# A change to a kernel

A Trainium2 kernel in raw Bass. Each change is traced through the code before it is run; then its result is given, and at the end why.

## The inputs

From the reference program:

~~~python
D_MODEL = 1024
BATCH = 1
SEQ = 256
DEPTH = 2
DEC_BATCH = 8
DEC_SEQ = 8
PAST_LEN = 2048
PAGE_SIZE = 128
GLA_HEADS = 4
GLA_DK = 64
GLA_DV = 128
GLA_RANK = 16
GLA_TAU = 16.0
GLA_CHUNK = 64
SB_HEADS = 4
SB_DIM = 64
SB_BLOCK = 128
SB_BIAS_INIT = -8.0
CONV_CH = 256
CONV_WIDTH = 31
D_FF = 2816
EPS = 1e-6
GLA_QK = GLA_HEADS * GLA_DK
GLA_V = GLA_HEADS * GLA_DV
SB_W = SB_HEADS * SB_DIM
MIX_WIDTH = GLA_V + SB_W + CONV_CH
IN_SIZES = (GLA_QK, GLA_QK, GLA_V, GLA_V, GLA_RANK, SB_W, SB_W, SB_W, 2 * CONV_CH)
IN_COLS = sum(IN_SIZES)
kernel_name = "hymba_gla_stickbreak_conformer_macaron_step"
_drawn_inputs = setup_inputs
def setup_inputs(seed: int = 0) -> dict:
    key = jax.random.key(seed)
    keys = jax.random.split(key, 32)
    f32 = jnp.float32
    nrm = lambda i, shape, scale: jax.random.normal(keys[i], shape, f32) * scale
    gain = lambda i, shape: 1.0 + 0.02 * jax.random.normal(keys[i], shape, f32)
    n_pages = PAST_LEN // PAGE_SIZE
    n_used = DEC_BATCH * n_pages
    n_pool = n_used + (n_used + 3) // 4
    page_table = jax.random.permutation(keys[4], n_pool)[:n_used].reshape(DEC_BATCH, n_pages).astype(jnp.int32)
    L, D, F = DEPTH, D_MODEL, D_FF
    return {
        'x_prompt': nrm(0, (BATCH, SEQ, D), 1.0),
        'x_sample': nrm(1, (DEC_BATCH, DEC_SEQ, D), 1.0),
        'cache_sb_k': nrm(2, (L, n_pool, PAGE_SIZE, SB_HEADS, SB_DIM), 1.0),
        'cache_sb_v': nrm(3, (L, n_pool, PAGE_SIZE, SB_HEADS, SB_DIM), 1.0),
        'page_table': page_table,
        'state_gla': nrm(5, (L, DEC_BATCH, GLA_HEADS, GLA_DK, GLA_DV), 1.0),
        'state_conv': nrm(6, (L, DEC_BATCH, CONV_WIDTH - 1, CONV_CH), 0.5),
        'ffn1_norm_pre': gain(7, (L, D)),
        'ffn1_norm_post': gain(8, (L, D)),
        'ffn1_w_gate': nrm(9, (L, D, F), D ** -0.5),
        'ffn1_w_up': nrm(10, (L, D, F), D ** -0.5),
        'ffn1_w_down': nrm(11, (L, F, D), F ** -0.5),
        'mix_norm_pre': gain(12, (L, D)),
        'mix_norm_post': gain(13, (L, D)),
        'w_in': nrm(14, (L, D, IN_COLS), D ** -0.5),
        'gla_w_a2': nrm(15, (L, GLA_RANK, GLA_QK), GLA_RANK ** -0.5),
        'gla_b_a': nrm(16, (L, GLA_QK), 0.1),
        'gla_norm': gain(17, (L, GLA_V)),
        'sb_bias': SB_BIAS_INIT + nrm(28, (L, SB_HEADS), 0.1),
        'conv_w': nrm(18, (L, CONV_WIDTH, CONV_CH), CONV_WIDTH ** -0.5),
        'conv_b': nrm(19, (L, CONV_CH), 0.02),
        'conv_norm_g': gain(20, (L, CONV_CH)),
        'conv_norm_b': nrm(21, (L, CONV_CH), 0.02),
        'w_out': nrm(22, (L, MIX_WIDTH, D), MIX_WIDTH ** -0.5),
        'ffn2_norm_pre': gain(23, (L, D)),
        'ffn2_norm_post': gain(24, (L, D)),
        'ffn2_w_gate': nrm(25, (L, D, F), D ** -0.5),
        'ffn2_w_up': nrm(26, (L, D, F), D ** -0.5),
        'ffn2_w_down': nrm(27, (L, F, D), F ** -0.5),
    }
def setup_inputs(seed=0):
    import zlib
    import numpy as np
    out = dict(_drawn_inputs(seed))
    spreads = {}
    factors = {'ffn1_norm_post': 2.881,
     'gla_norm': 14.361,
     'sb_bias': 8.0,
     'conv_norm_g': 16.857,
     'conv_norm_b': 16.859,
     'ffn2_norm_pre': 3.912,
     'ffn2_norm_post': 16.243,
     'mix_norm_post': 3.111}
    for name, (base, spread) in spreads.items():
        noise = np.random.default_rng([zlib.crc32(name.encode()), seed]).standard_normal(out[name].shape)
        drawn = base * np.exp(spread * noise) if base else spread * noise
        out[name] = __import__('jax').numpy.asarray(drawn.astype(out[name].dtype))
    for name, factor in factors.items():
        out[name] = (out[name] * factor).astype(out[name].dtype)
    return out
~~~

## The kernel

This version passes the check below. Parts that the changes do not touch are left out, as marked.

~~~python
from contextlib import ExitStack
import numpy as np
import concourse.bass as bass
from concourse import mybir
ALU = mybir.AluOpType
ACT = mybir.ActivationFunctionType
F32 = mybir.dt.float32
F32R = mybir.dt.float32r
U8 = mybir.dt.uint8
I32 = mybir.dt.int32
P = 128
D = 1024
# ... lines 13 to 56 left out
    parts, at, n = [], {}, 0
# ... lines 58 to 61 left out
        at[name] = (n, n + a.shape[1])
# ... lines 63 to 79 left out
    put("head_of", (qhead[:, None] == np.arange(H)[None, :]).astype(np.float32))
    put("batch_of", (b[:, None] == np.arange(DB)[None, :]).astype(np.float32))
    put("eps", np.full((P, 1), EPS))
    level = np.zeros((P, 8, P), np.uint8)
    level[:, 0] = np.eye(P)
    for n_, w in enumerate(LEVELS):
        s, q = i[:, None], i[None, :]
        level[:, n_ + 1] = (s // (2 * w) == q // (2 * w)) & (s % (2 * w) < w) & (q % (2 * w) >= w)
    return np.concatenate(parts, 1), at, level.reshape(P, 8 * P)
CONST, AT, LEVEL = constants()
SEMAPHORES = """
ident_loaded const_loaded pages_loaded x_loaded0 x_loaded1 x_stored x_turned x_placed pre_loaded pre_turned pre_placed par_loaded row_loaded state_loaded state_out conv_out
w_loaded0 w_loaded1 w_loaded2 w_loaded3 w_loaded4 w_loaded5 w_loaded6 w_loaded7 w_hi w_lo w_used act_step dve_step par_turned par_placed
par_ready sq_ready sx_done x_mean gate_r gt_ready r_ready h_hi h_lo v_turned v_placed x_ready gate_act gate_up gu_hi gu_lo f_ready
fsq_ready ss_done post_mean zin_act zin_dve glu_ready cleared cst_turned cst_placed rs_turned rs_placed sk_turned sk_placed
cso_turned cso_placed loga_pre loga_x loga_neg loga_l b_ready qk_d qk_e qk_ready qk_used att_done rect_done gates_ready khat_d khat_e khat_ready
knat_turned knat_ready knm_ready s1_prod st_prod s1_ready s2_ready st_done o_prod o_sq o_mean o_r o_read o_done
conv_packed conv_y conv_mean conv_d conv_v conv_var conv_r conv_n conv_done
bq_ready qb_ready pz_prod pz_neg pz_l pz_sp pz_cum pz_lw pz_w po_done
zn_prod zn_neg zn_l zn_lw wn_ready wn_turned wn_placed
kz_loaded ks_loaded0 ks_loaded1 kp_loaded0 kp_loaded1 vs_loaded0 vs_loaded1 vp_loaded0 vp_loaded1 kt_turned kt_copied kt_used
z_placed z_l lw_ready w_ready wt_turned wt_placed v_used po_prod oq_placed oq_turned so_done mix_hi mix_lo y_turned y_placed
"""
def per_layer():
    n = dict(state_loaded=64, state_out=112, conv_out=48, cst_turned=1, cst_placed=4, rs_turned=1, rs_placed=2, cleared=9, zin_act=6,
             zin_dve=NIN - 6, glu_ready=2, loga_pre=1, loga_x=2, loga_neg=1, loga_l=1, b_ready=2, qk_d=7, qk_e=7, qk_ready=7, qk_used=12,
             att_done=20, rect_done=6, gates_ready=1, khat_d=2, khat_e=4, khat_ready=2, knat_turned=1, knat_ready=2, knm_ready=1,
             s1_prod=1, s1_ready=1, s2_ready=2, st_prod=4, st_done=16, o_prod=4, o_sq=4, o_mean=4, o_r=4, o_read=4, o_done=4, conv_packed=2,
             conv_y=1, conv_mean=1, conv_d=2, conv_v=2, conv_var=1, conv_r=1, conv_n=2, conv_done=2, bq_ready=1, qb_ready=4, pz_prod=1,
             pz_neg=3, pz_l=3, pz_sp=3, pz_cum=1, pz_lw=3, pz_w=3, po_prod=1, po_done=1, zn_prod=1, zn_neg=1, zn_l=1, zn_lw=1,
             wn_ready=1, wn_turned=1, wn_placed=1, sk_turned=1, sk_placed=2, cso_turned=1, cso_placed=2, v_turned=6, v_placed=18,
             kz_loaded=256, ks_loaded0=448, ks_loaded1=448, kp_loaded0=448, kp_loaded1=448, vs_loaded0=512, vs_loaded1=512, vp_loaded0=512, vp_loaded1=512,
             kt_turned=64, kt_copied=64, kt_used=16, z_placed=ITS, z_l=ITS, lw_ready=ITS, w_ready=ITS, wt_turned=ITS,
             wt_placed=ITS, v_used=ITS, oq_placed=2, oq_turned=2, so_done=8, mix_hi=8, mix_lo=8)
    return n
def level_parts(n_):
    return n_ + 1 + min(n_ + 1, 4)
def level_copies(n_):
    return 2 * (min(n_ + 1, 6) + min(n_ + 1, 4))
def zin_done(at, m):
    if m < 13:
        return at("zin_dve", m + 1)
    return at("zin_act", m - 12) if m < 19 else at("zin_dve", m - 5)
def slots():
    slot = []
    for l in range(L):
        other = 4 * (l % 2)
        attn = 4 - other
        slot += [(u + other) % SLOTS for u in range(U_FFN)]
        slot += [attn + m if m < 4 else other + (m - 4) % 4 for m in range(NIN)]
        slot += [other + (n + 3) % 4 if n < 4 else attn + n - 4 for n in range(KD)]
        slot += [(u + other) % SLOTS for u in range(U_FFN)]
    return slot
SLOT = slots()
TURN = [SLOT[:u].count(SLOT[u]) for u in range(len(SLOT))]
# ... lines 135 to 145 stand in the diff
        self.eng, self.own, self.count, self.last = eng, own, {}, None
    def __call__(self, ins, sem=None):
        sem = self.own if sem is None else sem
        ins.then_inc(sem, 1)
        self.count[sem.name] = self.count.get(sem.name, 0) + 1
        self.last = (sem, self.count[sem.name])
        return ins
    def settle(self):
        self.eng.wait_ge(*self.last)
def tiles_of(u):
    v = u % U_END
    v = v - U_FFN2 if v >= U_FFN2 else v
    return DOWN[(v - 2 * FT) % 3][1] if 2 * FT <= v < U_FFN else KD
def build(nc, ins, outs):
    stack = ExitStack()
    top = [nc.sbuf_base + 31 & ~31]
    def sb(name, shape, dt=F32, at=None):
        size = int(np.prod(shape[1:])) * (1 if dt == U8 else 4)
        size = size + 31 & ~31
        where = top[0] if at is None else at[0]
        if at is None:
            top[0] += size
        else:
            at[0] += size
        return nc.alloc_sbuf_tensor_at(name, shape, dt, offset=where)
    const = sb("const", [P, CONST.shape[1]])
    level = sb("level", [P, 8, P], U8)
    xT = sb("xT", [P, KD, T])
    raw_at = top[0]
    raw = sb("raw", [P, SLOTS, 8, P])
    w_l = sb("w_l", [P, SLOTS, 8, P], F32R, at=[raw_at])
    w_at = top[0]
    w_h = sb("w_h", [P, SLOTS, 8, P], F32R)
    h_at = top[0]
    hh = sb("hh", [P, KD, T], F32R)
    hl = sb("hl", [P, KD, T], F32R)
    h_end = top[0]
    fT = sb("fT", [P, KD, T])
    sq_at = top[0]
    sq = sb("sq", [P, 2, T])
    ss_at = top[0]
    ss = sb("ss", [P, T])
    sx = sb("sx", [P, T])
    rs = sb("rs", [P, T])
    rln = sb("rln", [P, T])
    rsT = sb("rsT", [P, NT])
    ht_at = top[0]
    ht = sb("ht", [P, 2, T])
    par_all = sb("par_all", [P, L, NPAR])
    sbb_all = sb("sbb_all", [P, L, H])
    wa2_all = sb("wa2_all", [16, L, 256])
    pages = sb("pages", [1, DB * PAGES], I32)
    base = top[0]
    a = [base]
    guh = sb("guh", [P, FT, T], F32R, a)
# ... lines 201 to 278 left out
    with nc.Block() as block:
        @block.sync
        def _(sp_):
# ... lines 282 to 305 left out
            for l in range(L):
                U = l * U_END
                def at(name, n):
                    return sm[name], l * per[name] + n
# ... lines 310 to 322 left out
                def values(it):
                    page_ids(sp_, ids, it, (0, 1))
                    for b in (0, 1):
                        if it == 0:
                            sp_.wait_ge(*at("kt_turned", 60))
                        elif it == 1:
                            sp_.wait_ge(*at("kt_used", 15))
                        else:
                            sp_.wait_ge(*at("v_used", it - 1))
                        for n in range(4):
                            sp_.dma_start(heads(vpg[l][it % 2][:, b, n, :]), page(sp_, ids[4 * b + n], ins["cache_sb_v"], l)).then_inc(sm[f"vs_loaded{it % 2}"], 16)
# ... lines 334 to 345 left out
                for it in range(3):
                    values(it)
                    load(U + U_OUT + it, ins["w_out"], l, 0, it * P)
                load(U + U_OUT + 3, ins["w_out"], l, 0, 3 * P)
                for it in range(3, ITS):
                    values(it)
# ... lines 352 to 364 left out
        def _(pool):
# ... lines 366 to 370 left out
            for l in range(L):
                U = l * U_END
                def at(name, n):
                    return sm[name], l * per[name] + n
# ... lines 375 to 384 left out
                def values(it):
                    page_ids(pool, ids, it, (2, 3))
                    for i, b in enumerate((2, 3)):
                        if it == 0:
                            pool.wait_ge(*at("kt_turned", 64))
                        elif it == 1:
                            pool.wait_ge(*at("kt_used", 16))
                        else:
                            pool.wait_ge(*at("v_used", it - 1))
                        for n in range(4):
                            pool.dma_start(heads(vpg[l][it % 2][:, b, n, :]), page(pool, ids[4 * i + n], ins["cache_sb_v"], l)).then_inc(sm[f"vp_loaded{it % 2}"], 16)
# ... lines 396 to 443 left out
                for it in range(ITS):
                    values(it)
# ... lines 446 to 453 left out
        def _(pe):
# ... lines 455 to 566 left out
            for l in range(L):
# ... lines 568 to 570 left out
                def at(name, n):
                    return sm[name], l * per[name] + n
# ... lines 573 to 731 left out
                        pe.wait_ge(*at("rect_done", 6))
                    pe.matmul(bank[7][:, 0:256], wTn[:, g, :], svn[:, 2, :], start=True, stop=False, skip_group_check=True)
                def values(it):
                    pe.wait_ge(*at("wt_placed", it + 1))
                    pe.wait_ge(*at(f"vs_loaded{it % 2}", 128 * (it // 2 + 1)))
                    pe.wait_ge(*at(f"vp_loaded{it % 2}", 128 * (it // 2 + 1)))
                    for j in range(4):
                        for b in range(G):
                            last = pe.matmul(bank[7][32 * b:32 * b + 32, 0:256], wT[:, it, j, 32 * b:32 * b + 32],
                                             vpg[l][it % 2][:, b, j, :], start=False, stop=(j == 3 and it % 4 == 3), skip_group_check=True)
                    last.then_inc(sm["v_used"], 1)
                entry(U + U_IN, M1, [in_bank(m) for m in range(4)])
                for m in range(4, NIN):
                    u, out = U + U_IN + m, in_bank(m)[:, 0:T]
                    if m < 7:
                        if m == 4:
                            keys_early_copied(l, l)
                        unit(u, out, hh, hl)
                        if m == 4:
                            x_mean(M1, bank[7])
                        if m == 6:
                            turn_state()
                        continue
                    h, last_h = TURNS[m][0], TURNS[m][-1]
                    if h < 2 * ITS:
                        turn_keys(h, (0, 1))
                    if 0 < h <= 2 * ITS:
                        scores(h - 1)
                    if m == 8:
                        new_scores()
                    if 14 <= m < 18:
                        level_sample(m - 14)
                    if m == 22:
                        turn_khat()
                    pe.wait_ge(*zin_done(at, m - 7 if m < 9 else m - 2))
                    if h == last_h:
                        unit(u, out, hh, hl, part=range(4))
                    else:
                        unit(u, out, hh, hl, part=range(3))
                        turn_keys(h, (2, 3))
                        unit(u, out, hh, hl, part=range(3, 5))
                        turn_keys(last_h, (0, 1))
                        unit(u, out, hh, hl, part=range(5, 6))
                        scores(h)
                        unit(u, out, hh, hl, part=range(6, 7))
                    if last_h < 2 * ITS:
                        turn_keys(last_h, (2, 3))
                    if m == 9:
                        log_gates()
                    if m == 11:
                        turn_rows()
                        new_weights()
                    if m == 12:
                        turn_conv()
                    if 13 <= m < 21:
# ... lines 787 to 795 stand in the diff
                def gla_outputs(pair):
                    def mm(h, cols, lhs, rhs, first=False, end=False):
                        return pe.matmul(bank[O_BANK[h % 2]][:, cols], lhs, rhs, start=first, stop=end, skip_group_check=True)
                    vh = [slice(h * DV, (h + 1) * DV) for h in range(H)]
                    for h in pair:
# ... lines 801 to 806 stand in the diff
                    for b in range(DB):
                        c = slice(TP + DT * b, TP + DT * b + DT)
                        for h in pair:
                            r, p_ = head(h)
                            last = mm(h, c, st[r, b, p_, :], qt[r, 0, p_, c], end=(b == DB - 1))
                            if b == DB - 1:
                                last.then_inc(sm["o_prod"], 1)
                def gla_means(pair):
                    for h in pair:
                        pe.wait_ge(*at("o_sq", h + 1))
                        pe.matmul(bank[MEAN_BANK[h]][:, 0:T], cst_("mean_dv"), osq[:, h, :], start=True, stop=True).then_inc(sm["o_mean"], 1)
                def outputs(g):
                    pe.wait_ge(*at("oq_placed", g + 1))
                    for p_ in range(2):
                        last = pe.transpose(bank[7][:, 256 + p_ * P:256 + (p_ + 1) * P], oq[:, p_ * P:(p_ + 1) * P], cst_("ident"))
                    last.then_inc(sm["oq_turned"], 1)
                def out_part(first, stop):
                    for i in range(first, stop):
                        k = MIX_ORDER[i]
                        pe.wait_ge(*at("mix_lo", i + 1))
                        for n in range(4):
                            u = U + U_OUT + n
                            if i == 0:
                                pe.wait_ge(sm["w_lo"], u + 1)
                            pe.matmul(bank[n][:, 0:T], w_h[:, SLOT[u], k, :], hh[:, k, :], start=(i == 0), stop=False)
                            pe.matmul(bank[n][:, 0:T], w_h[:, SLOT[u], k, :], hl[:, k, :], start=False, stop=False)
                            last = pe.matmul(bank[n][:, 0:T], w_l[:, SLOT[u], k, :], hh[:, k, :], start=False, stop=(i == KD - 1))
                            if i == KD - 1:
                                last.then_inc(sm["w_used"], 1)
                def pz_products(h):
                    r, p_ = head(h)
                    pe.matmul(bank[h % 2][:, p_ * P:(p_ + 1) * P], ks[r, p_, P:TP], qs[r, p_, P:TP], start=True, stop=True)
                    return pe.matmul(bank[2 + h % 2][:, p_ * TP:(p_ + 1) * TP], ks[r, p_, 0:P], qs[r, p_, 0:TP], start=True, stop=True)
                pe.wait_ge(*at("kt_copied", 64))
                pe.wait_ge(*zin_done(at, NIN - 2))
                pz_products(0)
                pe.wait_ge(*zin_done(at, NIN - 1))
                for h in range(1, H):
                    last = pz_products(h)
                last.then_inc(sm["pz_prod"], 1)
                pe.wait_ge(*at("knat_ready", 2))
                pe.wait_ge(*at("wt_placed", 3))
                for ch in range(2):
                    for h in range(H):
                        r, p_ = head(h)
# ... lines 852 to 859 stand in the diff
                values(2)
                pe.wait_ge(*at("pz_neg", 3))
                pe.wait_ge(*at("wt_placed", 4))
                gla_means((0, 1))
                for n in range(3):
                    pe.wait_ge(*at("pz_sp", n + 1))
                    pe.matmul(bank[n][:, :], cst_("from_here"), ps_t[:, n, :], start=True, stop=(n == 0), skip_group_check=True)
                for p_ in range(2):
                    o = bank[1 + p_][:, :].rearrange("p (h t) -> p h t", h=2)[:, :, P:TP]
                    later = ps_t[:, 0, 2 * P * p_:2 * P * (p_ + 1)].rearrange("p (h t) -> p h t", h=2)
                    last = pe.matmul(o, cst_("ones"), later, start=False, stop=True, skip_group_check=True)
                last.then_inc(sm["pz_cum"], 1)
                values(3)
                pe.wait_ge(*at("o_read", 2))
                gla_outputs((2, 3))
                turn_weights(4)
                outputs(0)
                pe.wait_ge(*at("pz_w", 3))
                for h in range(H):
                    r, p_ = head(h)
                    c0 = p_ * TP
                    pe.matmul(bank[3][r, c0:c0 + TP], svn[:, 0, h * DK:(h + 1) * DK],
                              ps_z[:, 1 + p_, (h % 2) * TP:(h % 2 + 1) * TP], start=True, stop=False, skip_group_check=True)
                    last = pe.matmul(bank[3][r, c0 + P:c0 + TP], svn[:, 1, h * DK:(h + 1) * DK],
                                     ps_z[:, 0, h * P:(h + 1) * P], start=False, stop=True, skip_group_check=True)
                last.then_inc(sm["po_prod"], 1)
                gla_means((2, 3))
                pe.wait_ge(*at("po_done", 1))
                pe.wait_ge(*at("conv_y", 1))
                for c in range(2):
                    last = pe.matmul(bank[3][:, 0:T], cst_("mean_ch"), yT[:, c, :], start=(c == 0), stop=(c == 1))
                last.then_inc(sm["conv_mean"], 1)
                new_values(1)
                values(4)
                pe.wait_ge(*at("knm_ready", 1))
                for b in range(DB):
                    if b == 2:
                        pe.wait_ge(*at("conv_d", 2))
                    if b == 4:
                        pe.wait_ge(*at("o_r", 4))
                    for h in range(H):
                        r, p_ = head(h)
                        c0 = (b % 2) * 256 + p_ * DV
                        last = pe.matmul(bank[S_BANK[b // 2]][r, c0:c0 + DV], knm[:, b, h * DK:(h + 1) * DK],
                                         gv[0:TS, 2, h * DV:(h + 1) * DV], start=True, stop=True)
                    if b % 2:
                        last.then_inc(sm["st_prod"], 1)
                turn_weights(5)
                values(5)
                pe.wait_ge(*at("conv_v", 2))
                pe.wait_ge(*at("wt_placed", 6))
                for c in range(2):
                    last = pe.matmul(bank[5][:, 0:T], cst_("mean_ch"), csq[:, c, :], start=(c == 0), stop=(c == 1))
                last.then_inc(sm["conv_var"], 1)
# ... lines 914 to 917 left out
                values(6)
                out_part(2, 4)
                turn_weights(7)
                values(7)
# ... lines 922 to 940 left out
        def _(act):
# ... lines 942 to 1025 left out
            for l in range(L):
                U = l * U_END
                M1 = 3 * l + 1
                def at(name, n):
                    return sm[name], l * per[name] + n
# ... lines 1031 to 1070 left out
                            A(nsa(att[c0:c0 + w, 0:2, h2::2, c0 + w:c0 + 2 * w].rearrange("p n h t -> p (n h) t"),
                                  bank[6 + h2][c0:c0 + w, 0:4 * w].rearrange("p (a t) -> p a t", a=4), ACT.Copy), sm["rect_done"])
                def copy_keys(h, batches):
                    if h in KEYS_EARLY[l]:
                        return
                    for b in batches:
                        act.wait_ge(*at("kt_turned", 4 * h + b + 1))
                        if h >= 2:
                            act.wait_ge(*at("kt_used", h - 1))
                        A(nsa(kT[l][:, h % 2, b].rearrange("p a c -> p (a c)"), bank[2 + b % 2][:, :], ACT.Copy), sm["kt_copied"])
                def place_scores(it):
                    act.wait_ge(*at("kt_used", 2 * it + 2))
                    if it == 0:
                        act.wait_ge(*at("bq_ready", 1))
                    else:
                        act.wait_ge(*at("lw_ready", it))
                    A(nsa(z_[:, it, :], bank[4][:, :], ACT.Identity, bias=bq[:, :]))
                    A(nsa(t_[:, :], bank[4][:, :], ACT.Abs, bias=bq[:, :]), sm["z_placed"])
                def softplus(it):
                    A.settle()
                    A(nsa(t_[:, :], t_[:, :], ACT.Exp, scale=-1.0))
                    A.settle()
                    A(nsa(t_[:, :], t_[:, :], ACT.Ln, bias=1.0), sm["z_l"])
                def weights(it):
                    act.wait_ge(*at("lw_ready", it + 1))
                    A(nsa(z_[:, it, :], z_[:, it, :], ACT.Exp), sm["w_ready"])
                def place_weights(it):
                    act.wait_ge(*at("wt_turned", it + 1))
                    A(nsa(wT[:, it].rearrange("p n c -> p (n c)"), bank[5][:, :], ACT.Copy), sm["wt_placed"])
                place_state()
                hi(U + U_IN + 8)
                for m in range(7, NIN):
                    what = UNITS_IN[m][0]
                    for h in TURNS[m]:
                        if h < 2 * ITS:
                            copy_keys(h, (0, 1))
                        if m == 7:
                            place_queries()
                        if h >= 2 and h % 2 == 0:
                            place_scores(h // 2 - 1)
                        if h == TURNS[m][0]:
                            hi(U + U_IN + m + 2)
                        if h < 2 * ITS:
                            copy_keys(h, (2, 3))
                        if m == 7:
                            act.wait_ge(*at("zin_dve", 6))
                            A(nsa(fT[:, 4, :], fT[:, 4, :], ACT.Sigmoid), sm["glu_ready"])
                        if m == 8:
                            act.wait_ge(*at("zin_dve", 8))
                            A(nsa(fT[:, 5, :], fT[:, 5, :], ACT.Sigmoid), sm["glu_ready"])
                            exp_ln()
                            act.wait_ge(*at("zn_neg", 1))
                            A(nsa(tn[:, :, :], tn[:, :, :], ACT.Exp))
                            A.settle()
# ... lines 1125 to 1131 stand in the diff
                        for p_ in range(2):
                            A(nsa(dd[:, 0, p_, :], bank[6 + p_][:, 0:T], ACT.Identity, bias=par("gla_b_a", p_)), sm["loga_x"])
                    if m == 10:
                        act.wait_ge(*at("zn_lw", 1))
                        A(nsa(zn[:, :, :], zn[:, :, :], ACT.Exp), sm["wn_ready"])
                        act.wait_ge(*at("loga_neg", 1))
                        A(nsa(dd[:, 1], dd[:, 1], ACT.Exp))
                        A.settle()
                        A(nsa(dd[:, 1], dd[:, 1], ACT.Ln, bias=1.0), sm["loga_l"])
                    if m == 11:
                        act.wait_ge(*at("wn_turned", 1))
                        act.wait_ge(*at("cleared", 7))
                        A(nsa(wTn[0:TS, :, :].rearrange("p g c -> p (g c)"), bank[6][0:TS, 0:256], ACT.Copy), sm["wn_placed"])
                        act.wait_ge(*at("sk_turned", 1))
                        A(nsa(skn[:, 0:2, :], bank[7][:, :].rearrange("p (n c) -> p n c", n=2), ACT.Copy), sm["sk_placed"])
                        A(nsa(skn[0:TS, 2, :], bank[6][0:TS, 256:512], ACT.Copy), sm["sk_placed"])
                    if m == 12:
                        decays(1)
                        act.wait_ge(*at("cso_turned", 1))
                        A(nsa(cso[0:4 * HALO, 0:2, :], bank[7][0:4 * HALO, :].rearrange("p (g c) -> p g c", g=2), ACT.Copy), sm["cso_placed"])
                        A(nsa(cso_p[0:HALO, :], bank[6][0:HALO, 0:256], ACT.Copy), sm["cso_placed"])
                        decays(2)
                    if 13 <= m < 18:
                        decays(m - 10)
                    if m == 20:
                        act.wait_ge(*at("khat_d", 2))
                        A(nsa(dd[:, 0], dd[:, 0], ACT.Exp, scale=1.0 / 16), sm["khat_e"])
                        A(nsa(dd[:, 1], bb[:, :, :], ACT.Exp, scale=1.0 / 16), sm["khat_e"])
                        A(nsa(aend[:, :, 0:2], bb[:, :, P - 1:TP:P], ACT.Exp, scale=1.0 / 16), sm["khat_e"])
                        A(nsa(aend[:, :, 2:10], bb[:, :, TP + DT - 1:T:DT], ACT.Exp, scale=1.0 / 16), sm["khat_e"])
                    if m in (19, 20):
                        place_rects(m - 13)
                    if 14 <= m < 20:
# ... lines 1165 to 1172 stand in the diff
                act.wait_ge(*at("knat_turned", 1))
                act.wait_ge(sm["w_used"], U + U_IN + NIN)
                A(nsa(kn[:, 0:2, :], bank[6][:, :].rearrange("p (n c) -> p n c", n=2), ACT.Copy), sm["knat_ready"])
                A(nsa(kn[0:TS, 2, :], bank[4][0:TS, 0:256], ACT.Copy), sm["knat_ready"])
                act.wait_ge(*at("s1_prod", 1))
                A(nsa(s1[:, :, :].rearrange("p a v -> p (a v)"), bank[5][:, 0:256], ACT.Copy), sm["s1_ready"])
                def squares(pair):
                    for h in pair:
                        act.wait_ge(*at("o_prod", h + 1))
                        A(nsa(osq[:, h, :], bank[O_BANK[h % 2]][:, 0:T], ACT.Square), sm["o_sq"])
                def norms(pair):
                    for h in pair:
                        act.wait_ge(*at("o_mean", h + 1))
                        rsqrt(bank[MEAN_BANK[h]][:, 0:T], osq[:, h, :], rln[:, :], sm["o_r"])
                        A.settle()
                def mix_hi(tiles):
                    for j in tiles:
                        A(nsa(hh[:, j, 0:T], fT[:, j, :], ACT.Copy), sm["mix_hi"])
                for n in range(3):
                    act.wait_ge(*at("pz_neg", n + 1))
                    A(nsa(ps_t[:, n, :], ps_t[:, n, :], ACT.Exp))
                    A.settle()
                    A(nsa(ps_t[:, n, :], ps_t[:, n, :], ACT.Ln, bias=1.0), sm["pz_l"])
                squares((0, 1))
                place_weights(3)
                norms((0, 1))
                act.wait_ge(*at("zin_dve", NIN - 6))
                A(nsa(gate, gate, ACT.Silu), sm["gates_ready"])
                exp_ln()
                for n in range(3):
                    act.wait_ge(*at("pz_lw", n + 1))
                    A(nsa(ps_z[:, n, :], ps_z[:, n, :], ACT.Exp), sm["pz_w"])
                hi(U + U_OUT + 2)
                squares((2, 3))
                place_weights(4)
                act.wait_ge(*at("po_prod", 1))
                A(nsa(fT[:, 4:6, 0:TP], bank[3][:, :].rearrange("p (a t) -> p a t", a=2), ACT.Copy), sm["po_done"])
                hi(U + U_OUT + 3)
                norms((2, 3))
                for i in range(2):
                    act.wait_ge(*at("o_done", i + 1))
                    mix_hi(MIX_ORDER[i:i + 1])
                for c in range(2):
                    act.wait_ge(*at("conv_d", c + 1))
                    A(nsa(csq[:, c, :], yT[:, c, :], ACT.Square), sm["conv_v"])
                place_weights(5)
                act.wait_ge(*at("conv_var", 1))
                rsqrt(bank[5][:, 0:T], rs[:, :], rln[:, :], sm["conv_r"])
                for i in range(2, 4):
                    act.wait_ge(*at("o_done", i + 1))
                    mix_hi(MIX_ORDER[i:i + 1])
                place_weights(6)
                act.wait_ge(*at("conv_n", 2))
                for c in range(2):
# ... lines 1227 to 1248 left out
        def _(dve):
# ... lines 1250 to 1366 left out
            for l in range(L):
# ... lines 1368 to 1370 left out
                def at(name, n):
                    return sm[name], l * per[name] + n
# ... lines 1373 to 1428 left out
                def log_weights(it):
                    z, s = z_[:, it, :], s_[it % 2]
                    dve.wait_ge(*at("z_l", it + 1))
                    V(dve.scalar_tensor_tensor(t_[:, :], z, 0.0, t_[:, :], ALU.max, ALU.add))
                    V.settle()
                    later = sn[:, it // 4, 0:1] if it % 4 == 0 else s_[1 - it % 2][:, 0:1]
                    V(dve.tensor_tensor_scan(s[:, ::-1], cst_("ones", cols=1).to_broadcast([P, 512]), t_[:, ::-1], later, ALU.mult, ALU.add))
                    V.settle()
                    V(dve.tensor_tensor(z, z, s[:, :], ALU.subtract), sm["lw_ready"])
# ... lines 1438 to 1445 left out
                for m in range(7, NIN):
# ... lines 1447 to 1453 left out
                            dve.wait_ge(*at("glu_ready", c + 1))
                            V(dve.tensor_tensor(ext[:, c, HALO:HALO + TP], yT[:, c, 0:TP], fT[:, 4 + c, 0:TP], ALU.mult))
                            V(dve.tensor_tensor(ext[:, c, HALO + TP:].rearrange("p (b t) -> p b t", b=DB)[:, :, HALO:],
                                                yT[:, c, TP:T].rearrange("p (b t) -> p b t", b=DB),
                                                fT[:, 4 + c, TP:T].rearrange("p (b t) -> p b t", b=DB), ALU.mult))
                            V.settle()
                            V(dve.tensor_copy(cst[:, c, 0:DB * HALO].rearrange("p (b t) -> p b t", b=DB),
                                              ext[:, c, HALO + TP:].rearrange("p (b t) -> p b t", b=DB)[:, :, DT:]), sm["conv_packed"])
                    if m == 9:
                        dve.wait_ge(*at("zn_l", 1))
                        V(dve.scalar_tensor_tensor(tn[:, :, :], zn[:, :, :], 0.0, tn[:, :, :], ALU.max, ALU.add))
                        V.settle()
                        for g in range(DB // G):
                            V(dve.tensor_tensor_scan(sn[:, g, ::-1], cst_("ones", cols=TS), tn[:, g, ::-1], 0.0, ALU.mult, ALU.add))
                        V.settle()
                        V(dve.tensor_tensor(zn[:, :, :], zn[:, :, :], sn[:, :, :], ALU.subtract), sm["zn_lw"])
                    if m == 10:
                        dve.wait_ge(*at("loga_x", 2))
                        V(dve.scalar_tensor_tensor(dd[:, 1], dd[:, 0], -1.0, dd[:, 0], ALU.mult, ALU.min), sm["loga_neg"])
                    if m == 11:
                        dve.wait_ge(*at("loga_l", 1))
                        V(dve.scalar_tensor_tensor(dd[:, 0], dd[:, 0], 0.0, dd[:, 1], ALU.min, ALU.subtract))
                        V.settle()
                        for p_ in range(2):
                            V(dve.tensor_tensor_scan(bb[:, p_, :], cst_("gla_keep"), dd[:, 0, p_, :], 0.0, ALU.mult, ALU.add), sm["b_ready"])
                    if m == 12:
                        dve.wait_ge(*at("cleared", 6))
                        dve.wait_ge(sm["pages_loaded"], 32)
                        decay(1)
                        decay(2)
                    if 14 <= m < 18:
                        place_sample(m - 14)
                    if 13 <= m < 20:
                        if m == 13:
                            dve.wait_ge(*at("zin_dve", 13))
                        scale(m - 12)
                        if m < 18:
                            decay(m - 10)
                    if m == 20:
                        V.settle()
                        for d, x in ((dd[:, 0, :, 0:TP], bb[:, :, 0:TP]), (dd[:, 0, :, TP:T], bb[:, :, TP:T])):
                            n = P if x.shape[2] == TP else DT
                            x = x.rearrange("p a (n t) -> p a n t", t=n)
                            V(dve.tensor_tensor(d.rearrange("p a (n t) -> p a n t", t=n), x[:, :, :, n - 1:n].to_broadcast(x.shape), x, ALU.subtract), sm["khat_d"])
                    if m == 21:
                        dve.wait_ge(*at("khat_e", 4))
                        dve.wait_ge(*at("qk_used", level_parts(6)))
                        V(dve.tensor_tensor(kt[:, 0], gk[:, :, :], dd[:, 0], ALU.mult), sm["khat_ready"])
                        V(dve.tensor_tensor(qt[:, 0], gq[:, :, :], dd[:, 1], ALU.mult), sm["khat_ready"])
                    lo(U + U_IN + m + 2)
                    for k in range(TAPS_EARLY.get(m, 0)):
                        conv(taps)
                        taps += 1
                    if 13 <= m < 19:
                        if m > 13:
                            dve.wait_ge(*at("att_done", level_copies(m - 14)))
                        place_prompt(m - 13)
                    for h in TURNS[m]:
                        if h >= 2 and h % 2 == 0:
                            log_weights(h // 2 - 1)
                    for k in range(TAPS_LATE.get(m, 0)):
                        conv(taps)
                        taps += 1
                    if m < 13 or m >= 19:
                        scaled_in(m)
                def copy_outputs(g):
                    dve.wait_ge(*at("v_used", 4 * g + 4))
                    if g:
                        dve.wait_ge(*at("oq_turned", g))
                    V(dve.tensor_copy(oq[:, :], bank[7][:, 0:256]), sm["oq_placed"])
                def place_outputs(g):
                    dve.wait_ge(*at("oq_turned", g + 1))
                    for p_ in range(2):
                        for h2 in range(2):
                            r = slice(h2 * DK, (h2 + 1) * DK)
                            c0 = TP + 32 * g
                            src = bank[7][r, 256 + p_ * P:256 + (p_ + 1) * P].rearrange("p (b h q) -> p b h q", h=H, q=DT)[:, :, 2 * p_ + h2, :]
                            V(dve.tensor_copy(fT[r, 4 + p_, c0:c0 + 32].rearrange("p (b q) -> p b q", q=DT), src), sm["so_done"])
                def mix_lo(first, stop):
                    for i in range(first, stop):
                        j = MIX_ORDER[i]
                        dve.wait_ge(*at("mix_hi", i + 1))
                        V(dve.tensor_tensor(hl[:, j, 0:T], fT[:, j, :], hh[:, j, 0:T].bitcast(F32), ALU.subtract), sm["mix_lo"])
                dve.wait_ge(*at("pz_prod", 1))
                for n in range(3):
                    for h in range(H) if n == 0 else (2 * n - 2, 2 * n - 1):
                        bias = sbb[:, h:h + 1]
                        if n == 0:
                            V(dve.scalar_tensor_tensor(ps_z[:, 0, h * P:(h + 1) * P], bank[h % 2][:, h // 2 * P:(h // 2 + 1) * P], bias, cst_("causal"), ALU.add, ALU.add))
                        else:
                            c0 = (h % 2) * TP
                            o, i = ps_z[:, n, c0:c0 + TP], bank[2 + h % 2][:, h // 2 * TP:(h // 2 + 1) * TP]
                            V(dve.scalar_tensor_tensor(o[:, 0:P], i[:, 0:P], bias, cst_("causal"), ALU.add, ALU.add))
                            V(dve.tensor_scalar(o[:, P:TP], i[:, P:TP], bias, None, ALU.add))
                    V.settle()
                    V(dve.scalar_tensor_tensor(ps_t[:, n, :], ps_z[:, n, :], -1.0, ps_z[:, n, :], ALU.mult, ALU.min), sm["pz_neg"])
                    if n == 1:
                        dve.wait_ge(*at("s1_ready", 1))
                        for p_ in range(2):
                            V(dve.scalar_tensor_tensor(s2[:, p_, :], s1[:, p_, :], aend[:, p_, 1:2], bank[5][:, 256 + p_ * DV:256 + (p_ + 1) * DV], ALU.mult, ALU.add), sm["s2_ready"])
                for n in range(3):
                    dve.wait_ge(*at("pz_l", n + 1))
                    V(dve.scalar_tensor_tensor(ps_t[:, n, :], ps_z[:, n, :], 0.0, ps_t[:, n, :], ALU.max, ALU.add), sm["pz_sp"])
                def gla_read(pair):
                    for h in pair:
                        dve.wait_ge(*at("o_r", h + 1))
                        V(dve.scalar_tensor_tensor(osq[:, h, :], bank[O_BANK[h % 2]][:, 0:T], par("gla_norm", h), osq[:, h, :], ALU.mult, ALU.mult), sm["o_read"])
                def gla_gated(pair):
                    dve.wait_ge(*at("gates_ready", 1))
                    V.settle()
                    for h in pair:
                        V(dve.tensor_tensor(fT[:, h, :], osq[:, h, :], gate[:, h, :], ALU.mult), sm["o_done"])
                V(dve.tensor_tensor(knm[:, :, :], kn[0:TS, 2:3, :].to_broadcast([TS, DB, 256]),
                                    cst_("batch_of", TS).unsqueeze(2).to_broadcast([TS, DB, 256]), ALU.mult), sm["knm_ready"])
                if taps < TAPS:
                    conv(taps)
                gla_read((0, 1))
# ... lines 1571 to 1644 left out
~~~

## The check

Each version is built for the chip and then run in the instruction-level simulator with its race detector on. The run must end, and the outputs must be finite and agree with the reference within bounds. A version can fail by a data race, a semaphore race, a deadlock, NaN or inf, wrong values, a read of memory that it has not written, or a refusal by the build. The simulator fills memory that was never written with NaN and refuses most reads of bytes that still belong to an earlier tile.

## Change 1, to the kernel above

~~~diff
--- before.py
+++ after.py
@@ -135,11 +135,11 @@
 BEFORE = [max((v for v in range(u) if SLOT[v] == SLOT[u]), default=None) for u in range(len(SLOT))]
 TAPS_EARLY = {13: 1, 14: 1, 15: 1, 16: 1, 17: 1, 18: 1, 19: 1}
 TAPS_LATE = {9: 2, 10: 2, 11: 2, 12: 1, 14: 2, 16: 2, 18: 2, 19: 1, 20: 3, 21: 2, 22: 2}
-TURNS = {7: (0,), 8: (1,), 9: (2,), 10: (3, 4), 11: (5,), 12: (6, 7), 13: (8,), 14: (9,), 15: (10,), 16: (11,), 17: (12,), 18: (13,),
-         19: (14,), 20: (15,), 21: (16,), 22: (17,)}
+TURNS = {7: (1,), 8: (2,), 9: (3,), 10: (4, 5), 11: (6,), 12: (7, 8), 13: (9,), 14: (10,), 15: (11,), 16: (12,), 17: (13,), 18: (14,),
+         19: (15,), 20: (16,), 21: (17,), 22: (17,)}
 KEYS_EARLY = ((0,), (0, 1))
 SLOT_OF = {h: m for m, hs in TURNS.items() for h in hs}
-WEIGHTS_AT = {10: 0, 11: 1, 13: 2, 14: 3, 16: 4, 18: 5, 20: 6, 22: 7}
+WEIGHTS_AT = {9: 0, 11: 1, 12: 2, 13: 3, 15: 4, 17: 5, 19: 6, 21: 7}
 MEAN_BANK = (3, 5, 0, 1)
 class Steps:
     def __init__(self, eng, own):
@@ -787,9 +787,10 @@
                         level_prompt(m - 13)
                     if 14 <= m < 20:
                         turn_values(m - 14)
-                    if m == 22:
+                    if m == 21:
                         new_values(0)
-                        values(0)
+                    if m >= 21:
+                        values(m - 21)
                     if m >= 20:
                         turn_weights(m - 20)
                     unit(u, out, hh, hl, part=range(4, KD) if h == last_h else range(7, KD))
@@ -801,6 +802,7 @@
                         mm(h, slice(0, P), gv[:, 0, vh[h]], att[:, 0, h, :], True)
                         mm(h, slice(P, TP), gv[:, 1, vh[h]], att[:, 1, h, :])
                         mm(h, slice(TP, T), gv[:, 2, vh[h]], att[:, 2, h, 0:TS])
+                    pe.wait_ge(*at("s1_ready", 1))
                     for h in pair:
                         r, p_ = head(h)
                         mm(h, slice(P, TP), s1[r, p_, :], qt[r, 0, p_, P:TP])
@@ -852,8 +854,6 @@
                         last = pe.matmul(bank[5][r, ch * 256 + p_ * DV:ch * 256 + (p_ + 1) * DV],
                                          kn[:, ch, h * DK:(h + 1) * DK], gv[:, ch, h * DV:(h + 1) * DV], start=True, stop=True, skip_group_check=True)
                 last.then_inc(sm["s1_prod"], 1)
-                values(1)
-                pe.wait_ge(*at("s1_ready", 1))
                 gla_outputs((0, 1))
                 pe.wait_ge(*at("s2_ready", 2))
                 turn_weights(3)
@@ -1125,7 +1125,7 @@
                             A(nsa(tn[:, :, :], tn[:, :, :], ACT.Ln, bias=1.0), sm["zn_l"])
                         if h >= 2 and h % 2 == 0:
                             softplus(h // 2 - 1)
-                    if m in WEIGHTS_AT and m < 22:
+                    if m in WEIGHTS_AT:
                         weights(WEIGHTS_AT[m])
                     if m == 9:
                         act.wait_ge(*at("loga_pre", 1))
@@ -1165,8 +1165,6 @@
                         place_values(m - 14)
                     if m >= 20:
                         place_weights(m - 20)
-                    if m == 22:
-                        weights(7)
                     if what in ("gv", "sv"):
                         act.wait_ge(sm["w_used"], U + U_IN + m + 1)
                         A(nsa(fT[:, 4 + (m + 1) % 2, :], in_bank(m)[:, 0:T], ACT.Copy), sm["zin_act"])
~~~

### Trace

1. The diff, hunk by hunk.
   - `TURNS` is moved one head-half earlier: 7:(1,), 8:(2,), 9:(3,), 10:(4,5), 11:(6,), 12:(7,8), 13:(9,) … 20:(16,), with 21 and 22 both (17,). No entry holds 0. `SLOT_OF` follows. `WEIGHTS_AT` becomes 9, 11, 12, 13, 15, 17, 19, 21.
   - PE: `new_values(0)` and `values(0)` go to m = 21 and `values(1)` to m = 22, in bank 7 with `wt_placed` and the page semaphores.
   - PE `gla_outputs`: the `s1_ready` wait moves behind the `att` matmuls. `values(1)` and the earlier wait are removed.
   - ACT: `weights(7)` leaves its special place at m = 22 and runs through `WEIGHTS_AT` at m = 21.

2. Duplicate and missing turns. With ITS = 8, h = 17 fails `h < 2 * ITS` and `0 < h <= 2 * ITS`, and it is odd, so the two entries of 17 issue no key or score work. Half 0 is in `KEYS_EARLY` for both layers, so `copy_keys(0, ...)` returned at once before too. `SLOT_OF` no longer has key 0; any reader of it is among the left-out lines.

3. Is each `weights(it)` after its `log_weights(it)`? DVE runs `log_weights(h // 2 - 1)` at h = 2, 4, 6, 8, 10, 12, 14, 16, which is now m = 8, 10, 11, 12, 14, 16, 18, 20. ACT runs `weights` at 9, 11, 12, 13, 15, 17, 19, 21, always one m later. For it = 7, `lw_ready` 8 comes from DVE m = 20, which waits `z_l` 8 from ACT m = 20. No cycle there.

4. Does m = 8 deadlock? PE issues `turn_keys(2,(0,1))`, `scores(1)` and `new_scores` before unit 8. ACT runs `place_scores(0)` on `kt_used` 2, then waits `zin_dve` 8, written by DVE at m = 7, and `zn_neg` 1, and only then runs `softplus(0)`. DVE `log_weights(0)` waits `z_l` 1. It must therefore have issued `zn_neg` earlier. That line is left out, so nothing is claimed from it.

5. First trip at m = 7. PE now runs `scores(0)` before unit 7 and fills bank 4. The `qb_ready` producer `place_queries` stands on ACT behind `copy_keys(1,(0,1))`, whose transposes PE has already issued. What frees bank 4 from its earlier projection is inside the left-out `scores` body. This stays undecided.

6. PE at m = 21. `values(0)` waits `wt_placed` 1, from ACT's `place_weights(0)` at m = 20, and 128 on `vs_loaded0` and `vp_loaded0`. Sync issues those 8 DMAs after `kt_turned` 60; the other queue waits 60 to 64 similarly (64 is half 15, PE m = 19). At m = 22 `values(1)` waits `wt_placed` 2, from ACT m = 21, fed by `turn_weights(1)` on PE at m = 21. Sync's `load(U + U_OUT)` between the two value loads reuses slot `other + 3`, last held by unit 19, already past. `values(2)` on the queue needs `v_used` 1, now met sooner. No loop of waits.

7. Bank 7 at m = 21. The visible wait in `new_values` is `rect_done` 6, and ACT's last rectangles are in its m = 20 pass, after `place_values(5)` at m = 19. Both the bank and `svn` are thus settled on the ACT side. `turn_khat` at m = 22 fills banks 6 and 4 (the reads into `kn` show it), not 7.

8. The removed wait before `gla_outputs((0, 1))`. The early matmuls read `att` and `gv`. ACT wrote its shares before `knat_ready` 2, which PE waits on. DVE's last `att` writes are at m = 18, before unit 22's `zin_dve`, which PE also waits on. The output banks cannot be 0 to 3 (live pz), 5 (s1, still read for `s2`) or 7 (values), so they are 4 and 6, read out by `knat_ready`. `s1` itself is read only after the moved wait. That move is sound.

9. What else does `log_weights(0)` read, one m earlier? Its line is `later = sn[:, it // 4, 0:1] if it % 4 == 0 else s_[1 - it % 2][:, 0:1]`. For it = 0 this is `sn[:, 0, 0:1]`, the initial value of the scan. The visible writer of `sn` is the DVE block `if m == 9`: `tensor_tensor_scan(sn[:, g, ::-1], ...)`, after `zn_l` 1.
   - Before: TURNS[9] = (2,), so at m = 9 the block ran first and `log_weights(0)` came later in the same pass.
   - After: TURNS[8] = (2,), so DVE reaches `log_weights(0)` at the end of m = 8, before the block at m = 9 has been issued.
   Nothing can rescue this: it is program order on one engine, and the Trainium skill describes the VectorE queue as strict FIFO. No semaphore in `log_weights` names `sn`. For it = 4 the read is at m = 14, after m = 9, and is fine.

10. What does that read return? In layer 0 nothing in the printed lines has put the new tokens' suffix sum there. If the bytes of `sn` are untouched, they are NaN. The scan starts from that NaN, so all 512 columns of `s_[0]` are NaN, then `z - s`, then `weights(0)`. `later` for it = 1, 2, 3 comes from `s_`, so the NaN runs through four iterations into `wT`, bank 7 and `so_done`. If the allocation of `sn` (left out) shares bytes with feed-forward buffers, the read is finite but stale. `sb_bias` is about -64 (-8 times 8), so these weights are tiny and a moderate stale value might not show beyond the bounds. In layer 1 it may be the former layer's `sn` or overlaid data, with the same two branches.

11. Is it a race as well? The write at m = 9 and the read at m = 8 are both DVE, and the `V.settle()` right behind the scan in `log_weights(0)` stands between them, so the detector need not name it. No new operand form is introduced and no space changes.

12. Weighing. The early read of `sn` is certain on every schedule, and it is met in layer 0 at m = 8, before any undecided point after it. Bank 4 at m = 7 and `SLOT_OF` depend on unseen lines. The forecast is that unwritten `sn` enters the scan as NaN and spreads. The alternatives are a stale finite value that the very negative bias hides, or one that shows as wrong numbers.

Verdict before the run: it produces NaN or inf (chance of passing: 24 in 100).

### Result

The version read memory that it had not written, or went out of bounds.

~~~text
RuntimeError: Attempt to read data for sbuf tensor sn_83 (id: 40) accessed memory that's potentially conflicting with
  - guh_69 (line 170, 
~~~

## Trying a fix

Step 9 found this fault: the refused tensor `sn_83` is the scan's initial value in `log_weights(0)` at m = 8. The cut message says its bytes still conflict with `guh_69`. `sn` has to be written before that read, so its block must run at m = 8.

~~~diff
--- before.py
+++ after.py
@@ -1458,5 +1458,5 @@
                             V(dve.tensor_copy(cst[:, c, 0:DB * HALO].rearrange("p (b t) -> p b t", b=DB),
                                               ext[:, c, HALO + TP:].rearrange("p (b t) -> p b t", b=DB)[:, :, DT:]), sm["conv_packed"])
-                    if m == 9:
+                    if m == 8:
                         dve.wait_ge(*at("zn_l", 1))
                         V(dve.scalar_tensor_tensor(tn[:, :, :], zn[:, :, :], 0.0, tn[:, :, :], ALU.max, ALU.add))
~~~

The block now precedes `log_weights(0)` in the same DVE pass, and its settle after both scans covers the read. ACT signals `zn_l` before `softplus(0)`, and the failed run reached the scan, so `zn_neg` comes early enough. No count or space changes. The risk is a second fault behind the first: bank 7 used from m = 21, bank 4 at layer 1's m = 7, or an unseen reader of `SLOT_OF`. The odds favour a pass. Chance of passing: 68 in 100.

The patched version passed the check.

The pass confirms, in the simulator and not on a chip, that the scan now writes `sn` before `log_weights(0)` reads it. This cures the fault and gives up nothing of the change. `lo(U + U_IN + m + 2)` at m = 8 now stands behind `zn_l` 1. "its block must run at m = 8" is too strong: delaying the read to m = 9, behind the block, would also put the write first.

## Why change 1 failed

The deciding rule, that the simulator refuses most reads of bytes that still belong to an earlier tile, comes from the check; the order comes from the code. Before the change, `TURNS[9] = (2,)` put the read behind the scan and its `V.settle()`. A chip would be harmed too: the VectorE queue is FIFO by the Trainium skill, so a stale seed would carry over `s_` through four iterations. The size of the output error was not run.

The trace in hindsight. Step 9 decided it, and it holds; the predicted symptom does not. Step 12 is false in "unwritten `sn` enters the scan as NaN and spreads": the read was refused because its bytes conflict with another tile's. Step 10 had named that branch, "shares bytes with feed-forward buffers", but expected finite stale values rather than a refusal.

Step 4's `zn_neg` order, step 5's bank 4 and step 2's `SLOT_OF` rested on left-out lines; step 8 inferred the output banks. The patched version keeps the new `TURNS` and keeps `log_weights(0)` in pass 8, so its pass settles these doubts, for the simulator only. For step 4 the failing run already spoke: the refused read stands behind the wait on `z_l` 1, which ACT could signal only after `zn_neg` 1. Step 6 is wrong in a detail that decides nothing: for it = 0 the other queue waits for `kt_turned` 64 alone, not "60 to 64". No second fault showed.

To carry over. When a schedule table moves a call to an earlier pass, list every buffer the call reads, first-iteration seeds included, and find the pass that writes each. Where buffers overlay one another, the early read meets another tile's bytes.
